# A change to a kernel

A Trainium2 kernel in raw Bass. Each change is traced through the code before it is run; then its result is given, and at the end why.

## The inputs

From the reference program:

~~~python
D_MODEL = 1024
BATCH = 1
SEQ = 256
DEPTH = 2
CHUNK = 64
Q_BLOCK = 128
ROPE_THETA = 500000.0
HEAD_DIM = 64
MLA_HEADS = 8
DIFF_HEADS = 4
FOX_HEADS = 4
D_MIX = (MLA_HEADS + DIFF_HEADS + FOX_HEADS) * HEAD_DIM
MLA_Q_RANK = 384
MLA_KV_RANK = 256
MLA_NOPE = 64
MLA_ROPE = 32
MLA_V = HEAD_DIM
DIFF_QK = HEAD_DIM // 2
DIFF_V = HEAD_DIM
DIFF_ROT = DIFF_QK // 4
DIFF_W = DIFF_HEADS * HEAD_DIM
FOX_W = FOX_HEADS * HEAD_DIM
IN_SPLITS = (MLA_Q_RANK, MLA_KV_RANK, MLA_ROPE,
             DIFF_W, DIFF_W, DIFF_W,
             FOX_W, FOX_W, FOX_W, FOX_HEADS)
IN_COLS = MLA_Q_RANK + MLA_KV_RANK + MLA_ROPE + 3 * DIFF_W + 3 * FOX_W + FOX_HEADS
N_EXPERTS = 16
N_GROUPS = 4
GROUP_SIZE = N_EXPERTS // N_GROUPS
TOP_K = 2
D_EXPERT = 512
DEEPNORM_ALPHA = (2 * DEPTH) ** 0.25
DEEPNORM_BETA = (8 * DEPTH) ** -0.25
LN_EPS = 1e-5
RMS_EPS = 1e-6
NEG_INF = -1e30
F32 = jnp.float32
D_FF = 2816
FFN_RESIDUAL = 0.5
SSD_HEADS = 16
SSD_HEAD_DIM = 64
SSD_GROUPS = 2
WINDOW = 128
def setup_inputs(seed=0):
    out = dict(first_inputs(seed))
    for name, value in second_inputs(seed + 1).items():
        if name != "x":
            out[name + "_2"] = value
    return out
def setup_inputs(seed=0):
    import zlib
    import numpy as np
    out = dict(_drawn_inputs(seed))
    spreads = {}
    factors = {'mla_q_norm_g': 8.0,
     'mla_kv_norm_g': 3.213,
     'diff_lam_k1': 3.323,
     'diff_subln_g': 2.715,
     'mem_norm_2': 7.332,
     'mem_knorm_2': 8.0,
     'ssd_conv_b_2': 3.858,
     'attn_bqkv_2': 4.569,
     'attn_qnorm_2': 7.84,
     'attn_knorm_2': 8.0,
     'attn_sinks_2': 18.825,
     'attn_bo_2': 4.142,
     'xattn_norm_2': 8.0,
     'xattn_qnorm_2': 8.0}
    for name, (base, spread) in spreads.items():
        noise = np.random.default_rng([zlib.crc32(name.encode()), seed]).standard_normal(out[name].shape)
        drawn = base * np.exp(spread * noise) if base else spread * noise
        out[name] = jnp.asarray(drawn.astype(out[name].dtype))
    for name, factor in factors.items():
        out[name] = (out[name] * factor).astype(out[name].dtype)
    return out
~~~

## The kernel

This version passes the check below. Parts that the changes do not touch are left out, as marked.

~~~python
from collections import Counter, namedtuple
from dataclasses import dataclass
from contextlib import ExitStack
import math
import numpy as np
import concourse.bass as bass
from concourse import mybir
F32 = mybir.dt.float32
F32R = mybir.dt.float32r
I32 = mybir.dt.int32
ACT = mybir.ActivationFunctionType
ALU = mybir.AluOpType
AXX = mybir.AxisListType.X
D, T, DEPTH, HD = 1024, 256, 2, 64
F, NE, FE = 2816, 16, 512
CW = 2048
NS, NR = 3, 3
# ... lines 18 to 46 left out
    hi = (np.asarray(x, np.float32).view(np.uint32) & 0xFFFFF000).view(np.float32)
# ... lines 48 to 108 left out
    return sum(c for _, c in ROWS[stage])
def plan_moving(K, N, wide=512):
    out = []
    for n0 in range(0, N, wide):
# ... lines 113 to 116 left out
            out.append((n0, w, k0, min(per, kt - k0)))
    return out
def pack_moving(W, wide=512):
# ... lines 120 to 125 stand in the diff
    return np.stack([g, u], axis=1).reshape(-1)
def pack_down(W, f):
    return W[f * 128:(f + 2) * 128].reshape(2, 128, -1).transpose(1, 0, 2).reshape(-1)
# ... lines 129 to 142 left out
def pack_experts(G, U, W):
    nf = FE // 128
    return [pack_quad(G[f // nf], U[f // nf], f % nf - f % 2, f % 2) if kind == "gu" else pack_down(W[f // nf], f % nf)
            for kind, f in plan_experts()]
def sizes_moving(K, N, wide=512):
    return [w * n for _, w, _, n in plan_moving(K, N, wide)]
WZ = 352
STREAM = []
# ... lines 151 to 157 stand in the diff
           ("ssd_xbc", [CW] * 6), ("ssd_z", sizes_moving(D, D + 16, WZ)), ("pool_in", sizes_moving(D, D)),
           ("pool_w", [CW]), ("out_pool", sizes_moving(D, D)), ("out_ssd", sizes_moving(D, D)),
           ("xwq0", sizes_moving(D, D)), ("xwo0", sizes_moving(D, D)), ("ffn20", [CW] * len(plan_gated(F // 128))),
           ("ffn11", [CW] * len(plan_gated(F // 128))), ("wkv", sizes_moving(D, 512)), ("wq1", sizes_moving(D, 512)), ("wq2", sizes_moving(D, 512)),
           ("wo_1", sizes_moving(512, D)), ("wo_2", sizes_moving(512, D)),
           ("xwq1", sizes_moving(D, D)), ("xwo1", sizes_moving(D, D)), ("ffn21", [CW] * len(plan_gated(F // 128)))]
def pack_weights(i):
    out = {}
    for l in range(DEPTH):
# ... lines 167 to 170 left out
        for n in ("dq", "dk"):
            cols[n] = cols[n].reshape(D, 4, 2, 32).transpose(0, 2, 1, 3).reshape(D, 256)
        for n in ("fq", "fk"):
            cols[n] = cols[n].reshape(D, 2, 2, 64).transpose(0, 2, 1, 3).reshape(D, 256)
        w_in = np.concatenate([cols[n] for n in IN_ORDER], axis=1)
# ... lines 176 to 182 stand in the diff
            wi = i[n + "_wi_2"][l]
            out[f"{n}{l}"] = pack_gated(wi[:, :F], wi[:, F:], i[n + "_wo_2"][l])
        out[f"xwq{l}"] = pack_moving(i["xattn_wq_2"][l])
        out[f"xwo{l}"] = pack_moving(i["xattn_wo_2"][l])
    out["mem_wkv"] = pack_moving(i["mem_wkv_2"])
# ... lines 188 to 191 left out
    even, odd = x[:, 0::2].reshape(D, 768), x[:, 1::2].reshape(D, 768)
# ... lines 193 to 239 left out
Mark = namedtuple("Mark", "sem value")
# ... lines 241 to 246 left out
class Clerk:
# ... lines 248 to 254 left out
    def tick(self, *keys, sem=None, by=1):
        sem = sem or self.name
        self.n[sem] += by
        for key in keys:
            self.K.at[key] = Mark(sem, self.n[sem])
        return self.K.sem[sem], by
# ... lines 261 to 263 left out
    def need(self, *keys):
        out = []
        for key in keys:
            if key is None or self.dry:
                continue
            if isinstance(key, list):
                out += self.need(*key)
                continue
            sem, value = key if isinstance(key, Mark) else self.K.at[key]
            if value > self.seen.get(sem, 0):
                self.seen[sem] = value
                out.append((self.K.sem[sem], value))
        return out
    def end(self, stage):
        self.K.at["end", stage, self.name] = self.last
    def chunk(self, name):
        i = self.chunks
        assert self.K.chunks[i][0] == name, (self.K.chunks[i], name)
        self.chunks += 1
        return i
# ... lines 284 to 289 left out
        after = Counter(c.n)
# ... lines 291 to 331 left out
    for _ in steps:
# ... lines 333 to 355 left out
def bc(ap, axis, n):
    ap = ap.unsqueeze(axis)
    shape = list(ap.shape)
    shape[axis] = n
    return ap.broadcast_to(shape)
def r3(ap, b):
    return ap.rearrange("p (a b) -> p a b", b=b)
def even_odd(ap, w):
    return ap.rearrange("p (s b d) -> p b s d", b=2, d=w)
PAIRS = [(0, 1), (2, 3)]
# ... lines 366 to 373 left out
class Kernel:
    def __init__(self, nc, ctx, d):
        self.nc, self.d = nc, d
        def sb(name, n, dt=F32):
            return ctx.enter_context(nc.sbuf_tensor(name, [128, n], dt))
        self.stage = [sb(f"stage{i}", CW // 2) for i in range(2 * NS)]
        self.hi = [sb(f"hi{i}", CW, F32R) for i in range(NR)]
        self.lo = [sb(f"lo{i}", CW, F32R) for i in range(NR)]
        self.thi = sb("thi", 8 * T, F32R)
        self.tlo = sb("tlo", 8 * T, F32R)
# ... lines 384 to 397 left out
        self.bank = [ctx.enter_context(nc.psum_tensor(f"bank{i}", [128, 512], F32)) for i in range(8)]
        names = ("pe", "act", "dve", "pool", "hi", "lo", "used", *(f"ld{i}" for i in range(2 * NS)),
                 "d_const", "d_mask", "d_x", "d_x1", "d_rw", "d_row", "d_ln", "d_late", "d_out")
        self.sem = {n: ctx.enter_context(nc.semaphore("s_" + n)) for n in names}
        self.at = {}
        self.ident = self.c("ident")
# ... lines 404 to 431 left out
    def room(self, at, n, count=None):
        if count is None:
            return self.scr[:, at:at + n]
        return [self.scr[:, at + i * n:at + (i + 1) * n] for i in range(count)]
# ... lines 436 to 446 left out
    def split_act(self, a, c):
        i = c.splits
        c.splits += 1
        if i >= len(self.chunks):
            return
        n = self.chunks[i][2]
        for p, (x, y) in enumerate(((0, n // 2), (n // 2, n))):
            for w in c.need(("ld", i, p), ("used", i - NR) if i >= NR else None):
                a.wait_ge(*w)
            a.activation(self.hi[i % NR][:, x:y], self.stage[(2 * i + p) % (2 * NS)][:, :y - x], ACT.Copy).then_inc(
                *c.tick(("hi", i, p), sem="hi"))
    def split_dve(self, v, c):
        i = c.splits
        c.splits += 1
        if i >= len(self.chunks):
            return
        n = self.chunks[i][2]
        for p, (x, y) in enumerate(((0, n // 2), (n // 2, n))):
            for w in c.need(("ld", i, p), ("hi", i, p), ("used", i - NR) if i >= NR else None):
                v.wait_ge(*w)
            v.tensor_tensor(self.lo[i % NR][:, x:y], self.stage[(2 * i + p) % (2 * NS)][:, :y - x],
                            self.hi[i % NR][:, x:y].bitcast(F32), ALU.subtract).then_inc(
                *c.tick(("lo", i, p), sem="lo"))
    def pieces(self, c, name, Kd, N, wide=512):
        kt = Kd // 128
        turn = 0
        for n0, w, k0, n in plan_moving(Kd, N, wide):
            c.chunk(name)
            yield turn, n0, w, k0 + n == kt
            turn += k0 + n == kt
    def moving_pe(self, t, c, S, name, Kd, N, ready, free, src=None, turned=False, pairs=PAIRS, wide=512, quarters=None):
        thi, tlo = src or (self.thi, self.tlo)
        np_ = len(pairs)
        kt = Kd // 128
        turn = 0
        for n0, w, k0, n in plan_moving(Kd, N, wide):
# ... lines 483 to 485 left out
            full = k0 + n == kt
# ... lines 487 to 492 left out
            def part(js, tts):
                for j in js:
                    for tt in tts:
                        xs = slice((k0 + j) * T + tt * 128, (k0 + j) * T + tt * 128 + 128)
                        ws = slice(j * w, (j + 1) * w)
# ... lines 498 to 511 left out
                m.then_inc(*c.tick(("used", i), *([(S, name, "mm", turn, 1)] if full else []), sem="used"))
            elif early:
# ... lines 514 to 517 left out
                m.then_inc(*c.tick(("used", i), *([(S, name, "mm", turn, tt) for tt in range(2)] if full else []),
                                   sem="used"))
            elif full:
                part(range(n), [0]).then_inc(*c.tick((S, name, "mm", turn, 0)))
                part(range(n), [1]).then_inc(*c.tick(("used", i), (S, name, "mm", turn, 1), sem="used"))
            else:
                part(range(n), range(2)).then_inc(*c.tick(("used", i), sem="used"))
            yield
            turn += full
    def pair_pe(self, t, c, S, name, f, bank, ready, free, turned=False):
        i = c.chunk(name)
        hi, lo = self.hi[i % NR], self.lo[i % NR]
        for x in c.need(("hi", i, 1), ("lo", i, 1), free, None if turned else ready):
            t.wait_ge(*x)
        def part(s, ks):
            out = self.bank[bank][:, s * T:(s + 1) * T]
            for k in ks:
                ws = slice((s * 8 + k) * 128, (s * 8 + k + 1) * 128)
# ... lines 536 to 547 left out
        part(1, range(8)).then_inc(*c.tick(("used", i), (S, "prod", f), sem="used"))
    def quad_pe(self, t, c, S, name, f, ready, free):
        i = c.chunk(name)
        hi, lo = self.hi[i % NR], self.lo[i % NR]
        for x in c.need(("hi", i, 1), ("lo", i, 1), free if f % 2 == 0 else None, ready):
            t.wait_ge(*x)
        for j in range(2):
            for s in range(2):
                out = self.bank[4 + (f - f % 2 + j) % 4][:, s * T:(s + 1) * T]
                for kk in range(4):
                    k = 4 * (f % 2) + kk
                    ws = slice(kk * 512 + (2 * s + j) * 128, kk * 512 + (2 * s + j + 1) * 128)
# ... lines 560 to 563 left out
        m.then_inc(*c.tick(("used", i), *([(S, "prod", f - 1), (S, "prod", f)] if f % 2 else []), sem="used"))
    def turn_pe(self, t, c, S, tag, src, kts, ready, free, b0=4, strip=None):
        strip = strip or (lambda tt, k: src(tt)[:, k * 128:(k + 1) * 128])
        for n, k0 in enumerate(range(0, kts, 2)):
            kk = min(2, kts - k0)
            bank = self.bank[b0 + n % 4]
            for w in c.need(ready, free[n]):
                t.wait_ge(*w)
            for j in range(kk):
                for tt in range(2):
                    m = t.transpose(bank[:, j * T + tt * 128:j * T + tt * 128 + 128],
                                    strip(tt, k0 + j), self.ident)
            m.then_inc(*c.tick((S, tag, "tp", n)))
    def turn_act(self, a, c, S, tag, kts, scale=None, free=None, hi=None, b0=4):
        hi = self.thi if hi is None else hi
# ... lines 579 to 590 left out
    def turn_dve(self, v, c, S, tag, kts, scale=None, free=None, hi=None, lo=None, b0=4):
        hi = self.thi if hi is None else hi
        lo = self.tlo if lo is None else lo
# ... lines 594 to 609 left out
    def turned(S, tag, kts=8):
        return [(S, tag, "lo", n) for n in range((kts + 1) // 2)]
# ... lines 612 to 626 left out
        for tt in range(2):
# ... lines 628 to 632 left out
        for tt in range(2):
# ... lines 634 to 646 left out
        for tt in range(2):
# ... lines 648 to 671 left out
        for tt in range(2):
            self.rms_act(a, c, S, ("n", tt), src[tt], 1, D, ready[tt], 64 + 8 * tt, junk)
    def rms_x_dve(self, v, c, S, src, out):
        for tt in range(2):
# ... lines 676 to 681 left out
        for tt in range(2):
# ... lines 683 to 690 left out
    def heads_pe(self, t, c, S, tag, src, n, width, ready, banks, free):
        for m, part in enumerate(self.blocks(n)):
            bank = self.bank[banks[m % len(banks)]]
            for w in c.need(ready, (S, tag, "ev", m - len(banks)) if m >= len(banks) else free[m]):
                t.wait_ge(*w)
            for j, (i, tt) in enumerate(part):
                ins = t.transpose(bank[0:width, j * 128:(j + 1) * 128], src(tt, i), self.ident)
            ins.then_inc(*c.tick((S, tag, "tp", m)))
    def heads_act(self, a, c, S, tag, n, width, dst, banks, p0=0, free=None):
        for m, part in enumerate(self.blocks(n)):
            if m % 2 == 0:
                for w in c.need((S, tag, "tp", m), free):
                    a.wait_ge(*w)
                i0 = part[0][0] * T
                a.activation(dst[p0:p0 + width, i0:i0 + len(part) * 128],
                             self.bank[banks[m % len(banks)]][0:width, :len(part) * 128], ACT.Copy).then_inc(
                    *c.tick((S, tag, "ev", m)))
    def heads_dve(self, v, c, S, tag, n, width, dst, banks, p0=0, free=None):
        for m, part in enumerate(self.blocks(n)):
            if m % 2:
                for w in c.need((S, tag, "tp", m), free):
                    v.wait_ge(*w)
                i0 = part[0][0] * T
                v.tensor_copy(dst[p0:p0 + width, i0:i0 + len(part) * 128],
                              self.bank[banks[m % len(banks)]][0:width, :len(part) * 128]).then_inc(
                    *c.tick((S, tag, "ev", m)))
    def heads(self, S, tag, n):
        return [(S, tag, "ev", m) for m in range(len(self.blocks(n)))]
# ... lines 719 to 726 left out
    def strips_act(self, a, c, S, tag, dst, bank, free=None):
# ... lines 728 to 730 left out
    def strips_dve(self, v, c, S, tag, dst, bank, free=None):
        for w in c.need((S, tag, "tp"), free):
            v.wait_ge(*w)
        v.tensor_copy(dst[:, 0:2 * T], self.bank[bank][:, :]).then_inc(*c.tick((S, tag, "ev")))
# ... lines 735 to 744 left out
    def attention_pe(self, t, c, S, units, ready, free, sc, pt, lean=False, order=None):
# ... lines 746 to 789 left out
    def attention_dve(self, v, c, S, units, pt, st2=None, lean=False, order=None):
# ... lines 791 to 858 left out
    def attention_act(self, a, c, S, units, sc, pt, order=None):
        for u, p in order or self.parts(len(units)):
# ... lines 861 to 874 left out
            elif p == 3:
                for w in c.need((S, "pT", u, 0), (S, "o", u - 2) if u > 1 else None):
                    a.wait_ge(*w)
                a.activation(pt[u % 2][:, 0:512], self.bank[4][:, :], ACT.Copy).then_inc(*c.tick((S, "pt", u, 0)))
            yield
    def gated_pe(self, t, c, S, name, plan, ready, turned, free4, free0, aside=None, quad=False):
        nf = max(f for k, f in plan if k == "gu") + 1
        for kind, f in plan:
# ... lines 883 to 900 left out
            for tt in range(2):
                for j, half in [(j, h) for h in range(2) for j in range(2)] if last else [(j, h) for j in range(2) for h in range(2)]:
                    at = ((f + j) % 4) * T + tt * 128
                    xs = slice(at, at + 128)
                    ws = slice(j * D + half * 512, j * D + half * 512 + 512)
# ... lines 906 to 911 left out
            m.then_inc(*c.tick(("used", i), (S, "down", f), (S, "sum", 1, 1), sem="used"))
# ... lines 913 to 917 left out
    def gated_act(self, a, c, S, name, plan, at, gate=False, aside=None, quad=False, factor=None):
        sil, val = self.room(at, T, 4), self.room(at + 4 * T, T, 4)
        for kind, f in plan:
# ... lines 921 to 924 left out
            for f in self.strips_then(f, quad, factor):
# ... lines 926 to 933 left out
                a.activation(self.ahi[:, sl], val[f % 4], ACT.Copy).then_inc(*c.tick((S, "ahi", f)))
            if aside:
                aside(f)
    def gated_pool(self, g, c, S, plan, at, gate, aside=None):
# ... lines 938 to 945 left out
    def gated_dve(self, v, c, S, name, plan, at, gate=False, aside=None, quad=False, factor=None):
# ... lines 947 to 975 left out
    def add_dve(self, v, c, S, name, pair_turn, bias=None, split=True):
        turn, n0, w, full = pair_turn
# ... lines 978 to 981 left out
        for tt in range(2):
# ... lines 983 to 992 left out
        for _ in self.pieces(c, name, D, D):
# ... lines 994 to 998 left out
        for tt in range(2):
# ... lines 1000 to 1017 left out
        for tt in range(2):
# ... lines 1019 to 1026 left out
    def turn_rows_pe(self, t, c, S, tag, src, ready, free):
        for tt in range(2):
            for n in range(4):
# ... lines 1030 to 1034 left out
                m.then_inc(*c.tick((S, tag, "tp", n)))
    def raw_turn_pe(self, t, c, S, before, free):
        for n in range(4):
# ... lines 1038 to 1043 left out
            m.then_inc(*c.tick((S, "n", "tp", n)))
# ... lines 1045 to 1049 left out
        for tt in range(2):
            self.half_means_dve(v, c, S, tt)
    def begin_act(self, a, c):
        for _ in range(NR - 1):
# ... lines 1054 to 1056 left out
        xs = self.mixer_rooms()["y"]
        for tt in range(2):
# ... lines 1059 to 1069 left out
    def before_mixer(self, l):
        return ("in", "lnin", self.mixer_rooms()["y"]) if l == 0 else (f"moe{l - 1}", "ln2_0", self.moe_rooms(l - 1)["y"])
    def mixer_rooms(self):
# ... lines 1073 to 1079 stand in the diff
        R["rt"] = [R["att"][1][:, 0:512], R["att"][1][:, 512:1024]]
        R["rt_late"] = [self.gb_[:, 1664:1920], self.room(at + 10240, 256)]
        R["lb"] = [proj[tt][:, 0:512] for tt in range(2)]
        R["o_mla"] = self.room(q_at, 512, 2)
        R["o_diff"] = [self.gb_[:, 1152 + 256 * tt:1408 + 256 * tt] for tt in range(2)]
# ... lines 1085 to 1087 left out
    def col(proj, tt, n):
        return proj[tt][:, IN_AT[n]:IN_AT[n] + IN_PARTS[n]]
    def mixer_units(self, l, S):
        R = self.mixer_rooms()
        qT, kT, fqT, fkT, lb = (R[n] for n in ("qT", "kT", "fqT", "fkT", "lb"))
        col = lambda tt, i: self.col(R["proj"], tt, i)
        cum = [self.st[:, 8:12], self.st[:, 12:16]]
        def unit(tt, heads, out, m, kT_, qT_, place, **kw):
            nk = 128 * (tt + 1)
            two = 2 if "lam" in kw else 1
            h0, ng = heads[0] // two, len(heads) // two
# ... lines 1099 to 1130 left out
        def vals(src, h0, two=1):
            return lambda j, k: src(k)[:, (h0 + j // two) * 64:(h0 + j // two + 1) * 64]
        units = []
        for tt, hs in ((0, range(8)), (1, range(4)), (1, range(4, 8))):
            units.append(unit(tt, list(hs), R["o_diff"], 128, kT, qT,
                              lambda h: (32 * (h // 2), 32 * (h // 2) + 32, h % 2 * T), scale=32 ** -0.5, lam=self.lam[:, 2:3],
                              ready=[(S, "dq", "ev"), (S, "dk", "ev")],
                              v=vals(lambda k: col(k, "dv"), hs[0] // 2, 2)))
        for tt in (0, 1):
            units.append(unit(tt, list(range(4)), R["o_fox"], 384, fkT, fqT,
                              lambda h: (64 * (h // 2), 64 * (h // 2) + 64, h % 2 * T), per=2, scale=0.125, shift=cum[tt],
                              ready=[(S, "fq", "ev"), (S, "fk", "ev"), (S, "cum"), (S, "lb")],
# ... lines 1143 to 1149 stand in the diff
            (2, 0), None, (2, 1), (3, 0), None, (2, 2), (3, 1), None,
            (2, 3), None, (3, 2), (2, 4), None, (3, 3), (4, 0), None, (4, 1), None, None, (3, 4), (4, 2), (4, 3), None,
            (4, 4), None, (5, 0), (5, 1), (6, 0), (5, 2), (6, 1), (5, 3), None, (6, 2), (5, 4), (7, 0), None, None, (7, 1),
            (6, 3), None, (7, 2), (6, 4), None, (7, 3), None, None, (7, 4), None, None]
    ORDER, BESIDE = placed(PLAN)
    def diff_squares_act(self, a, c, S, o):
        for tt in range(2):
            self.rms_act(a, c, S, ("dn", tt), o[tt], 4, 64, (S, "o", 2), 80 + 8 * tt, self.gb_[:, 1088:1152])
    def diff_means_dve(self, v, c, S):
        for tt in range(2):
            self.rms_dve(v, c, S, ("dn", tt), 4, 64, 1e-6, 80 + 8 * tt)
    def diff_pow(self, g, c, S):
        for tt in range(2):
            self.rms_pool(g, c, S, ("dn", tt), 4, 80 + 8 * tt)
    def diff_scaled_dve(self, v, c, l, S, o):
        lam_init = 0.8 - 0.6 * math.exp(-0.3 * l)
        for tt in range(2):
            x, col = r3(o[tt], 64), 80 + 8 * tt
            for w in c.need((S, ("dn", tt), "r")):
                v.wait_ge(*w)
            v.tensor_tensor(x, x, bc(self.st[:, col + 4:col + 8], 2, 64), ALU.mult).then_inc(*c.tick())
            for w in c.need(c.last):
# ... lines 1172 to 1181 stand in the diff
        for w in c.need("const" if l == 0 else joined(before)):
            t.wait_ge(*w)
        self.ln_turn_pe(t, c, S, "x", before, src, [None] * 4)
        x = self.turned(S, "x")
        for i, _ in enumerate(self.moving_pe(t, c, S, wi_a, D, 1024, x, [(None, None)] * 2, turned=True)):
# ... lines 1187 to 1189 left out
        two = [(6, 7)]
        def side():
# ... lines 1192 to 1204 left out
            self.turn_pe(t, c, S, "q", lambda tt: col(tt, "cq"), 3, (S, "lat", 0), [(S, "cum"), (S, "lb")], b0=6)
            yield
# ... lines 1207 to 1225 stand in the diff
            yield from self.moving_pe(t, c, S, wo_b, 512, D, ob, [ob], (self.thi[:, 4 * T:], self.tlo[:, 4 * T:]), pairs=two, quarters=0)
        mixed(self.attention_pe(t, c, S, self.mixer_units(l, S), None, [ev(wi_a, 0), ev(wi_a, 1),
# ... lines 1228 to 1237 left out
        for tt in range(2):
# ... lines 1239 to 1245 left out
        for tt in range(2):
            self.logits_pe(t, c, l, tt, 1)
        run(wo)
        c.end(S)
# ... lines 1250 to 1256 stand in the diff
        xT = R["att"][0], R["att"][1]
        for n in range(4):
            for w in c.need((S, "x", "tp", n)):
# ... lines 1260 to 1265 left out
            a.activation(self.thi[:, n * 512:(n + 1) * 512], xT[n // 2][:, n % 2 * 512:n % 2 * 512 + 512], ACT.Copy).then_inc(
                *c.tick((S, "x", "hi", n)))
        if l == 0:
            for w in c.need("masks"):
                a.wait_ge(*w)
            a.activation(self.maskr[:, :], self.room(2 * D, 640), ACT.Copy).then_inc(*c.tick())
        def proj_in(name, n_cols, c0):
            for turn, n0, w, full in self.pieces(c, name, D, n_cols):
                self.split_act(a, c)
                if full:
                    for x in c.need((S, name, "mm", turn, 0)):
                        a.wait_ge(*x)
                    a.activation(proj[0][:, c0 + n0:c0 + n0 + w], self.bank[(6 if c0 else PAIRS[turn][0])][:, :w],
                                 ACT.Copy).then_inc(*c.tick((S, name, "ev", turn, 0)))
# ... lines 1280 to 1284 left out
        for i, _ in enumerate(proj_in(wi_a, 1024, 0)):
# ... lines 1286 to 1299 left out
        def side():
# ... lines 1301 to 1321 left out
            for turn, n0, w, full in self.pieces(c, uq, 384, 768):
                self.split_act(a, c)
                for tt in range(2):
                    for x in c.need((S, uq, "mm", turn, tt)):
                        a.wait_ge(*x)
# ... lines 1327 to 1349 stand in the diff
            for _ in self.pieces(c, wo_b, 512, D):
                self.split_act(a, c)
# ... lines 1352 to 1357 left out
        for _ in self.pieces(c, wo_a, 512, D):
# ... lines 1359 to 1365 left out
    def rope(self, v, c, rt, x, H, half, cos, sin, after, *done):
        n = H * 2 * half
        t1, t2 = rt[0][:, :n], rt[1][:, :n]
        v4 = lambda y: y.rearrange("p (h s f) -> p h s f", s=2, f=half)
        co, si = (bc(bc(y, 1, 2), 1, H) for y in (cos, sin))
        x4 = x.rearrange("p h (s f) -> p h s f", s=2)
        for w in c.need(after, c.last):
            v.wait_ge(*w)
        v.tensor_tensor(v4(t1), x4, co, ALU.mult).then_inc(*c.tick())
        v.tensor_tensor(v4(t2), x4, si, ALU.mult).then_inc(*c.tick())
        for w in c.need(c.last):
            v.wait_ge(*w)
        v.tensor_tensor(x4[:, :, 0, :], v4(t1)[:, :, 0, :], v4(t2)[:, :, 1, :], ALU.subtract).then_inc(*c.tick())
        v.tensor_tensor(x4[:, :, 1, :], v4(t1)[:, :, 1, :], v4(t2)[:, :, 0, :], ALU.add).then_inc(*c.tick(*done))
# ... lines 1380 to 1386 left out
        for tt in range(2):
# ... lines 1388 to 1415 left out
            v.wait_ge(*w)
        v.tensor_scalar(ang, ang, pi, -pi, ALU.min, ALU.max).then_inc(*c.tick((S, "angle2")))
# ... lines 1418 to 1424 stand in the diff
        lam_init = 0.8 - 0.6 * math.exp(-0.3 * l)
        for w in c.need("const" if l == 0 else None):
# ... lines 1427 to 1438 left out
        rot = [(self.cos[:, tt * 20:tt * 20 + 16], self.sin[:, tt * 20:tt * 20 + 16],
                self.cos[:, tt * 20 + 16:tt * 20 + 20], self.sin[:, tt * 20 + 16:tt * 20 + 20]) for tt in range(2)]
        def proj_in(name, n_cols, c0):
            for turn, n0, w, full in self.pieces(c, name, D, n_cols):
                self.split_dve(v, c)
                if full:
                    for x in c.need((S, name, "mm", turn, 1)):
                        v.wait_ge(*x)
                    v.tensor_copy(proj[1][:, c0 + n0:c0 + n0 + w], self.bank[(7 if c0 else PAIRS[turn][1])][:, :w]).then_inc(
# ... lines 1448 to 1459 left out
        for i, _ in enumerate(proj_in(wi_a, 1024, 0)):
# ... lines 1461 to 1485 left out
        def side():
# ... lines 1487 to 1515 left out
            for b in range(2):
                v.scalar_tensor_tensor(r3(R["lb"][b], T)[0:4], bc(self.bank[7][0:4, 0:T], 1, 2), -8.0,
                                       bc(self.ident[0:4, 2 * b:2 * b + 2], 2, T), ALU.mult, ALU.mult).then_inc(
                    *c.tick((S, "lb")))
            self.turn_dve(v, c, S, "q", 3, hi=self.ahi, lo=self.alo, b0=6)
# ... lines 1521 to 1558 stand in the diff
            for turn, n0, w, full in self.pieces(c, wo_b, 512, D):
                self.split_dve(v, c)
                for _ in range(3):
                    yield
                for tt in range(2):
                    for x in c.need((S, wo_b, "mm", turn, tt)):
                        v.wait_ge(*x)
                    v.scalar_tensor_tensor(y[tt][:, n0:n0 + w], self.x(tt)[:, n0:n0 + w], ALPHA, self.bank[6 + tt][:, :w],
                                           ALU.mult, ALU.add).then_inc(*c.tick((S, wo_b, "ev", turn, tt)))
# ... lines 1568 to 1573 left out
        for turn, n0, w, full in self.pieces(c, wo_a, 512, D):
# ... lines 1575 to 1593 left out
        S = f"mix{l}"
        R = self.mixer_rooms()
# ... lines 1596 to 1613 left out
    def router_gains_dve(self, v, c, l):
        S, R = f"moe{l}", self.moe_rooms(l)
        wr = r3(self.rw, 16)
        for i, gb in enumerate("gb"):
# ... lines 1618 to 1620 left out
            v.tensor_tensor(R["wgb"][:, :, i, :], wr, bc(self.vecs[:, at:at + 8], 2, 16), ALU.mult).then_inc(*c.tick((S, "wgb")))
    def router_sums_pe(self, t, c, l):
        S, R = f"moe{l}", self.moe_rooms(l)
# ... lines 1624 to 1629 left out
        S, R = f"moe{l}", self.moe_rooms(l)
# ... lines 1631 to 1635 left out
    def router_turn_pe(self, t, c, l, half, tt):
        S, M = f"moe{l}", f"mix{l}"
        y = self.mixer_rooms()["y"]
        for n in (2 * half, 2 * half + 1):
# ... lines 1640 to 1644 left out
            if tt:
                m.then_inc(*c.tick((S, "yT", "tp", n), (S, "yT", "read", 1)))
            elif n == 3:
                m.then_inc(*c.tick((S, "yT", "read", 0)))
    def router_copy(self, e, c, l, n):
        S, R = f"moe{l}", self.moe_rooms(l)
# ... lines 1651 to 1653 left out
        if c.name == "act":
            e.activation(dst, src, ACT.Copy).then_inc(*c.tick((S, "yT", n)))
# ... lines 1656 to 1658 left out
        S, R, M = f"moe{l}", self.moe_rooms(l), f"mix{l}"
# ... lines 1660 to 1668 left out
        R = {"es": self.room(0, 2048), "xT": self.room(2048, 8 * T), "mm": self.room(4096, D, 2)}
# ... lines 1670 to 1690 left out
    def moe_pe(self, t, c, l):
        S, R = f"moe{l}", self.moe_rooms(l)
# ... lines 1693 to 1701 left out
        if l == DEPTH - 1:
            self.turn_pe(t, c, S, "mm", lambda tt: R["mm"][tt], 8, joined(S), [None] * 4)
            for _ in self.moving_pe(t, c, S, "mem_wkv", D, 2 * D, self.turned(S, "mm"), [(joined(S), joined(S))] * 2,
                                    turned=True):
                pass
        c.end(S)
    def moe_act(self, a, c, l):
        S, R = f"moe{l}", self.moe_rooms(l)
# ... lines 1710 to 1713 left out
        for tt in range(2):
            for w in c.need((f"mix{l}", "x", tt)):
                a.wait_ge(*w)
            a.activation(R["xhi"][tt], self.x(tt), ACT.Copy).then_inc(*c.tick((S, "xhi", tt)))
        arms(a, c, self.flag[0:1, 0:1], (S, "flag"), lambda: self.compact_act(a, c, l), lambda: self.dense_act(a, c, l), S)
        if l == DEPTH - 1:
# ... lines 1720 to 1722 left out
            for turn, n0, w, full in self.pieces(c, "mem_wkv", D, 2 * D):
# ... lines 1724 to 1726 left out
                for tt in range(2):
                    if n0 == D and tt == 0:
                        self.rms_x_act(a, c, "ffn10", [self.x(0), self.x(1)], self.xs(S), self.memk[:, 0:D])
                    if n0 < D:
                        for x in c.need((S, "mem_wkv", "mm", turn, tt)):
                            a.wait_ge(*x)
                        a.activation(R["mk"][tt][:, n0:n0 + w], self.bank[PAIRS[turn % 2][tt]][:, :w], ACT.Copy).then_inc(
# ... lines 1734 to 1738 left out
        S, R = f"moe{l}", self.moe_rooms(l)
# ... lines 1740 to 1747 left out
    def first_max(self, v, c, mx, out, x, order, n):
# ... lines 1749 to 1753 left out
        v.tensor_tensor(r3(out, n), r3(x, n), bc(mx, 2, n), ALU.is_equal).then_inc(*c.tick())
        for w in c.need(c.last):
            v.wait_ge(*w)
        v.tensor_tensor(r3(out, n), r3(out, n), bc(order, 1, 2), ALU.mult).then_inc(*c.tick())
# ... lines 1758 to 1762 left out
        v.tensor_tensor(r3(out, n), r3(out, n), bc(mx, 2, n), ALU.is_equal).then_inc(*c.tick())
    def moe_dve(self, v, c, l):
        S, R = f"moe{l}", self.moe_rooms(l)
# ... lines 1766 to 1781 left out
        for tt in range(2):
# ... lines 1783 to 1789 left out
        v.tensor_tensor(r3(bi, 16), r3(sc, 16), bc(self.row("moe", "rb"), 1, 2), ALU.add).then_inc(*c.tick())
        for w in c.need(c.last):
            v.wait_ge(*w)
        b4, pairs = r3(bi, 4), R["pairs"]
# ... lines 1794 to 1805 left out
        for tt in range(2):
# ... lines 1807 to 1845 left out
        for tt in range(2):
# ... lines 1847 to 1852 left out
        for turn, n0, w, full in self.pieces(c, "mem_wkv", D, 2 * D):
# ... lines 1854 to 1866 left out
        S, R = f"moe{l}", self.moe_rooms(l)
# ... lines 1868 to 1878 left out
        S, R = f"moe{l}", self.moe_rooms(l)
# ... lines 1880 to 1909 left out
        S, R = f"moe{l}", self.moe_rooms(l)
# ... lines 1911 to 1913 left out
        for tt in range(2):
# ... lines 1915 to 1928 left out
        S, R = f"moe{l}", self.moe_rooms(l)
# ... lines 1930 to 1933 left out
        S, R = f"moe{l}", self.moe_rooms(l)
# ... lines 1935 to 1947 left out
        for tt in range(2):
# ... lines 1949 to 1958 left out
        S, R = f"moe{l}", self.moe_rooms(l)
# ... lines 1960 to 1964 left out
    def compact_pe(self, t, c, l):
        S, R = f"moe{l}", self.moe_rooms(l)
# ... lines 1967 to 1983 left out
        for tt in range(2):
# ... lines 1985 to 1992 left out
        for kind, f in plan_experts():
# ... lines 1994 to 1996 left out
            if kind == "d":
# ... lines 1998 to 2005 left out
                for j in range(2):
                    xs = slice((p % 4) * T + j * C, (p % 4) * T + (j + 1) * C)
                    for half in range(2):
                        ws = slice(j * D + half * 512, j * D + half * 512 + 512)
# ... lines 2010 to 2013 left out
                m.then_inc(*c.tick(("used", i), (V, "down", p), sem="used"))
# ... lines 2015 to 2019 left out
            for kk in range(4):
# ... lines 2021 to 2023 left out
                xs, ws = slice(k * 512 + g * C, k * 512 + (g + 1) * C), slice(kk * 512, (kk + 1) * 512)
# ... lines 2025 to 2027 left out
            m.then_inc(*c.tick(("used", i), *([(V, "prod", p)] if f % 2 else []), sem="used"))
# ... lines 2029 to 2054 left out
        S, R = f"moe{l}", self.moe_rooms(l)
# ... lines 2056 to 2092 left out
        S, R = f"moe{l}", self.moe_rooms(l)
# ... lines 2094 to 2161 left out
        for tt in range(2):
# ... lines 2163 to 2180 left out
        gain, before = self.FFN[S]
        free = self.freed(before)
# ... lines 2183 to 2209 left out
        gain, before = self.FFN[S]
# ... lines 2211 to 2228 left out
        gain, before = self.FFN[S]
# ... lines 2230 to 2251 left out
        for tt in range(2):
# ... lines 2253 to 2282 left out
        S, before, wq, wo = f"cross{l}", ("ssd", "swa")[l], f"xwq{l}", f"xwo{l}"
        q, qT, P, pt = self.cross_rooms()
        free = self.freed(before)
        self.raw_turn_pe(t, c, S, before, free[4:])
        n_lo = self.turned(S, "n")
        def heads(n):
            self.heads_pe(t, c, S, ("h", n), lambda tt, i: q[tt][:, (4 * n + i) * 128:(4 * n + i + 1) * 128], 4, 128,
                          [(S, wq, "ev", n, tt) for tt in range(2)], (4 + 2 * n, 5 + 2 * n), n_lo[2 * n:2 * n + 2])
        for i, _ in enumerate(self.moving_pe(t, c, S, wq, D, D, n_lo, [free[0:2], free[2:4]], turned=True)):
# ... lines 2292 to 2294 left out
        for tt in range(2):
# ... lines 2296 to 2304 left out
        for tt in range(2):
# ... lines 2306 to 2312 left out
        for tt in range(2):
# ... lines 2314 to 2335 left out
        def heads(n):
            for w in c.need((S, ("h", n), "tp", 0)):
                a.wait_ge(*w)
            for i in range(2):
                a.activation(qT[:, (4 * n + i) * T:(4 * n + i + 1) * T], self.bank[4 + 2 * n][:, i * T:(i + 1) * T], ACT.Copy,
                             scale=self.vec(f"xqn{l}", i)).then_inc(*c.tick((S, ("h", n), "ev", 0)))
# ... lines 2342 to 2379 left out
        def heads(n):
            for w in c.need((S, ("h", n), "tp", 1)):
                v.wait_ge(*w)
            for i in range(2):
                v.tensor_scalar(qT[:, (4 * n + 2 + i) * T:(4 * n + 3 + i) * T], self.bank[5 + 2 * n][:, i * T:(i + 1) * T],
                                self.vec(f"xqn{l}", i), None, ALU.mult).then_inc(*c.tick((S, ("h", n), "ev", 1)))
# ... lines 2386 to 3227 left out
def program(nc, d, out):
    with ExitStack() as ctx:
        K = Kernel(nc, ctx, d)
# ... lines 3231 to 3264 left out
~~~

## The check

Each version is built for the chip and then run in the instruction-level simulator with its race detector on. The run must end, and the outputs must be finite and agree with the reference within bounds. A version can fail by a data race, a semaphore race, a deadlock, NaN or inf, wrong values, a read of memory that it has not written, or a refusal by the build. The simulator fills memory that was never written with NaN and refuses most reads of bytes that still belong to an earlier tile. The race detector takes semaphore waits and drains, with what follows from them, as order. Queue order serves between TensorE's matmuls and transposes, except in the row-tile case below; on another engine it does not order a compute instruction's write after an earlier compute instruction's read, whatever the distance. It also counts as data races, when nothing orders them, two engines on one PSUM bank and 32-partition quadrant, reads included; two matmuls from different row tiles of one tiling mode into one bank and quadrant; and two Pool instructions in which different Q7 cores both read or both write the same 16 partitions, the cores being counted from each operand's start partition. A wait on an engine's compute instruction covers its earlier compute instructions. Most reads of SBUF or PSUM bytes last written under another tensor's name are refused, padding included.

## Change 1, to the kernel above

~~~diff
--- before.py
+++ after.py
@@ -120,6 +120,8 @@
     K, N = W.shape
     return [W[k0 * 128:(k0 + n) * 128, n0:n0 + w].reshape(n, 128, w).transpose(1, 0, 2).reshape(-1)
             for n0, w, k0, n in plan_moving(K, N, wide)]
+def pack_still(W):
+    return W.reshape(2, 128, 4, 128).transpose(1, 2, 0, 3).reshape(-1)
 def pack_pair(G, U, f):
     g = G[:, f * 128:(f + 1) * 128].reshape(-1, 128, 128).transpose(1, 0, 2)
     u = U[:, f * 128:(f + 1) * 128].reshape(-1, 128, 128).transpose(1, 0, 2)
@@ -151,7 +153,7 @@
 for _l in range(DEPTH):
     STREAM += [(f"wi_a{_l}", sizes_moving(D, 1024)), (f"wi_b{_l}", sizes_moving(D, 1024)),
                (f"wi_c{_l}", sizes_moving(D, IN_COLS - 2048)), (f"uq{_l}", sizes_moving(384, 768)),
-               (f"ukv{_l}", sizes_moving(256, 1024)), (f"wo_b{_l}", sizes_moving(512, D)),
+               (f"ukv{_l}", [1024] + sizes_moving(256, 512)), (f"wo_b{_l}", sizes_moving(512, D)),
                (f"wo_a{_l}", sizes_moving(512, D)),
                (f"exp{_l}", [CW] * len(plan_experts()))]
 STREAM += [("mem_wkv", sizes_moving(D, 2 * D)), ("ffn10", [CW] * len(plan_gated(F // 128))),
@@ -176,7 +178,8 @@
         out[f"wi_a{l}"], out[f"wi_b{l}"] = pack_moving(w_in[:, :1024]), pack_moving(w_in[:, 1024:2048])
         out[f"wi_c{l}"] = pack_moving(w_in[:, 2048:])
         out[f"uq{l}"] = pack_moving(i["mla_w_uq"][l])
-        out[f"ukv{l}"] = pack_moving(i["mla_w_ukv"][l])
+        kv = i["mla_w_ukv"][l].reshape(256, 8, 2, 64)
+        out[f"ukv{l}"] = [pack_still(kv[:, :, 0].reshape(256, 512)), *pack_moving(kv[:, :, 1].reshape(256, 512))]
         out[f"wo_a{l}"], out[f"wo_b{l}"] = pack_moving(i["w_out"][l][:512]), pack_moving(i["w_out"][l][512:])
         out[f"exp{l}"] = pack_experts(i["exp_w_gate"][l], i["exp_w_up"][l], i["exp_w_down"][l])
         for n in ("ffn1", "ffn2"):
@@ -1073,7 +1076,7 @@
         q_at = 2 * IN_COLS
         at = q_at + 4096
         proj = self.room(0, IN_COLS, 2)
-        R = {"proj": proj, "q": self.room(q_at, 768, 2), "kf": self.room(q_at + 1536, 768, 2),
+        R = {"proj": proj, "q": self.room(q_at, 768, 2),
              "v": self.room(q_at + 3072, 512, 2), "att": self.room(at, 1024, 4),
              "qT": self.room(at + 4096, 8 * T), "kT": self.room(at + 6144, 8 * T),
              "fqT": self.room(at + 8192, 2 * T), "fkT": self.room(at + 9216, 2 * T), "y": self.room(at + 8192, D, 2)}
@@ -1143,7 +1146,7 @@
                               v=vals(lambda k: col(k, "fv"), 0)))
         for tt, hs in ((0, range(8)), (1, range(4)), (1, range(4, 8))):
             units.append(unit(tt, list(hs), R["o_mla"], 128, kT, qT, lambda h: (0, 96, h * T), scale=96 ** -0.5,
-                              ready=[self.heads(S, "hq", 8), self.heads(S, "hk", 8)],
+                              ready=[self.heads(S, "hq", 8), *[(S, "hk", "ev", n) for n in range(6)]],
                               v=vals(lambda k: R["v"][k], hs[0])))
         return units
     PLAN = [(0, 0), None, (0, 1), (1, 0), None, (0, 2), (1, 1), None, (0, 3), (1, 2), None, (0, 4), (1, 3), None, (1, 4), None,
@@ -1172,10 +1175,26 @@
                 v.wait_ge(*w)
             v.scalar_tensor_tensor(x, x, 1.0 - lam_init, bc(self.row("mla", "subln"), 1, 4),
                                    ALU.mult, ALU.mult).then_inc(*c.tick((S, "dn", tt)))
+    def keys_pe(self, t, c, S, name, ready, free):
+        i = c.chunk(name)
+        hi, lo = self.hi[i % NR], self.lo[i % NR]
+        for w in c.need(("hi", i, 1), ("lo", i, 1), ready, free):
+            t.wait_ge(*w)
+        for b in range(2):
+            for s in (2 * b, 2 * b + 1):
+                out = self.bank[6 + b][:, s % 2 * T:(s % 2 + 1) * T]
+                for k in range(2):
+                    ws, xs = slice((2 * s + k) * 128, (2 * s + k + 1) * 128), slice(k * T, (k + 1) * T)
+                    t.matmul(out, hi[:, ws], self.thi[:, xs], start=(k == 0), stop=False)
+                    t.matmul(out, hi[:, ws], self.tlo[:, xs], start=False, stop=False)
+                    m = t.matmul(out, lo[:, ws], self.thi[:, xs], start=False, stop=(k == 1))
+            m.then_inc(*c.tick((S, "hk", "mm", b), *([("used", i)] if b else []), sem="used" if b else None))
+    def keys_out(self, kT, b, odd):
+        return r3(kT, T)[0:64, 4 * b + odd:4 * b + odd + 3:2, :], r3(self.bank[6 + b][64 * odd:64 * odd + 64, :], T)
     def mixer_pe(self, t, c, l):
         S, (before, ln, src) = f"mix{l}", self.before_mixer(l)
         R = self.mixer_rooms()
-        proj, q, kf = R["proj"], R["q"], R["kf"]
+        proj, q = R["proj"], R["q"]
         col = lambda tt, i: self.col(proj, tt, i)
         wi_a, wi_b, wi_c, uq, ukv, wo_b, wo_a = (f"{n}{l}" for n in ("wi_a", "wi_b", "wi_c", "uq", "ukv", "wo_b", "wo_a"))
         ev = lambda name, turn: [(S, name, "ev", turn, tt) for tt in range(2)]
@@ -1207,19 +1226,22 @@
             yield from self.moving_pe(t, c, S, uq, 384, 768, self.turned(S, "q", 3), [self.turned(S, "q", 3)],
                                       (self.ahi, self.alo), pairs=two)
             self.turn_pe(t, c, S, "kv", lambda tt: col(tt, "ckv"), 2, (S, "lat", 1), ev(uq, 1), b0=6)
-            yield
-            for i, _ in enumerate(self.moving_pe(t, c, S, ukv, 256, 1024, self.turned(S, "kv", 2),
-                                                 [[self.turned(S, "kv", 2), (S, uq, "ev", 1, 1)]], pairs=two)):
-                yield
-                if i == 0:
-                    yield
-                    yield
-            self.heads_pe(t, c, S, "hq", lambda tt, h: q[tt][:, h * 96:(h + 1) * 96], 8, 96, (S, "qroped"), (6, 7), ev(ukv, 1))
-            yield
-            self.heads_pe(t, c, S, "hk", lambda tt, h: kf[tt][:, h * 96:(h + 1) * 96], 8, 96,
-                          ev(ukv, 0) + ev(ukv, 1), (6, 7), self.heads(S, "hq", 8)[2:])
-            yield
-            self.turn_pe(t, c, S, "ob", None, 4, [(S, "dn", 0), (S, "dn", 1), (S, "o", 4)], self.heads(S, "hk", 8)[2:], b0=6,
+            for w in c.need((S, "kroped"), ev(uq, 1)):
+                t.wait_ge(*w)
+            for tt in range(2):
+                m = t.transpose(self.bank[7][0:32, tt * 128:(tt + 1) * 128], col(tt, "kr"), self.ident)
+            m.then_inc(*c.tick((S, "kr", "tp")))
+            yield
+            kv, keys = self.turned(S, "kv", 2), [(S, "hk", "ev", n) for n in range(6)]
+            self.keys_pe(t, c, S, ukv, kv, keys[0:2])
+            yield
+            yield
+            yield
+            yield from self.moving_pe(t, c, S, ukv, 256, 512, kv, [[keys[2:4], keys[4:6]]], pairs=two)
+            self.heads_pe(t, c, S, "hq", lambda tt, h: q[tt][:, h * 96:(h + 1) * 96], 8, 96, (S, "qroped"), (6, 7), ev(ukv, 0))
+            yield
+            yield
+            self.turn_pe(t, c, S, "ob", None, 4, [(S, "dn", 0), (S, "dn", 1), (S, "o", 4)], self.heads(S, "hq", 8)[2:], b0=6,
                          strip=lambda tt, k: R["o_diff" if k < 2 else "o_fox"][tt][:, k % 2 * 128:k % 2 * 128 + 128])
             yield
             ob = self.turned(S, "ob", 4)
@@ -1250,7 +1272,7 @@
     def mixer_act(self, a, c, l):
         S, (before, ln, src) = f"mix{l}", self.before_mixer(l)
         R = self.mixer_rooms()
-        proj, q, kf, qT, kT = (R[n] for n in ("proj", "q", "kf", "qT", "kT"))
+        proj, q, qT, kT = (R[n] for n in ("proj", "q", "qT", "kT"))
         wi_a, wi_b, wi_c, uq, ukv, wo_b, wo_a = (f"{n}{l}" for n in ("wi_a", "wi_b", "wi_c", "uq", "ukv", "wo_b", "wo_a"))
         for w in c.need("const" if l == 0 else joined(before)):
             a.wait_ge(*w)
@@ -1327,23 +1349,28 @@
                     a.activation(q[tt][:, n0:n0 + w], self.bank[6 + tt][:, :w], ACT.Copy).then_inc(*c.tick((S, uq, "ev", turn, tt)))
                 yield
             self.turn_act(a, c, S, "kv", 2, b0=6)
-            yield
-            for turn, n0, w, full in self.pieces(c, ukv, 256, 1024):
-                self.split_act(a, c)
-                for tt in range(2):
-                    h0 = n0 // 128
-                    for x in c.need((S, ukv, "mm", turn, tt), (S, "kroped")):
-                        a.wait_ge(*x)
-                    a.activation(r3(kf[tt], 96)[:, h0:h0 + 4, 0:64], r3(self.bank[6 + tt][:, :w], 128)[:, :, 0:64],
-                                 ACT.Copy).then_inc(*c.tick((S, ukv, "k", turn, tt)))
-                yield
-                if turn == 0:
-                    self.diff_squares_act(a, c, S, R["o_diff"])
-                    yield
-                    yield
+            for w in c.need((S, "kr", "tp")):
+                a.wait_ge(*w)
+            a.activation(r3(kT, T)[64:96, 0:4, :], bc(self.bank[7][0:32, 0:T], 1, 4), ACT.Copy).then_inc(*c.tick((S, "hk", "ev", 0)))
+            yield
+            c.chunk(ukv)
+            self.split_act(a, c)
+            for b in range(2):
+                for w in c.need((S, "hk", "mm", b)):
+                    a.wait_ge(*w)
+                a.activation(*self.keys_out(kT, b, 0), ACT.Copy).then_inc(*c.tick((S, "hk", "ev", 2 + 2 * b)))
+            yield
+            self.diff_squares_act(a, c, S, R["o_diff"])
+            yield
+            yield
+            c.chunk(ukv)
+            self.split_act(a, c)
+            for w in c.need((S, ukv, "mm", 0, 0)):
+                a.wait_ge(*w)
+            a.activation(R["v"][0], self.bank[6][:, :], ACT.Copy).then_inc(*c.tick((S, ukv, "ev", 0, 0)))
+            yield
             self.heads_act(a, c, S, "hq", 8, 96, qT, (6, 7))
             yield
-            self.heads_act(a, c, S, "hk", 8, 96, kT, (6, 7))
             yield
             self.turn_act(a, c, S, "ob", 4, hi=self.thi[:, 4 * T:], b0=6)
             yield
@@ -1418,7 +1445,7 @@
     def mixer_dve(self, v, c, l):
         S, (before, ln, src) = f"mix{l}", self.before_mixer(l)
         R = self.mixer_rooms()
-        proj, q, kf, vv, qT, kT, y = (R[n] for n in ("proj", "q", "kf", "v", "qT", "kT", "y"))
+        proj, q, vv, qT, kT, y = (R[n] for n in ("proj", "q", "v", "qT", "kT", "y"))
         col = lambda tt, i: self.col(proj, tt, i)
         row = lambda n: self.row("mla", n)
         wi_a, wi_b, wi_c, uq, ukv, wo_b, wo_a = (f"{n}{l}" for n in ("wi_a", "wi_b", "wi_c", "uq", "ukv", "wo_b", "wo_a"))
@@ -1521,38 +1548,39 @@
             scaled(1, "ckv", "kvg", 72)
             for tt in range(2):
                 cm, sm, _, _ = rot[tt]
-                self.rope(v, c, R["rt_late"], col(tt, "kr").unsqueeze(1), 1, 16, cm, sm, None)
-                for x in c.need(c.last):
-                    v.wait_ge(*x)
-                v.tensor_copy(r3(kf[tt], 96)[:, :, 64:96], bc(col(tt, "kr"), 1, 8)).then_inc(*c.tick((S, "kroped")))
+                self.rope(v, c, R["rt_late"], col(tt, "kr").unsqueeze(1), 1, 16, cm, sm, None, (S, "kroped"))
             yield
             for _ in self.pieces(c, uq, 384, 768):
                 self.split_dve(v, c)
                 yield
             self.turn_dve(v, c, S, "kv", 2, b0=6)
-            yield
-            for turn, n0, w, full in self.pieces(c, ukv, 256, 1024):
-                self.split_dve(v, c)
-                if turn == 0:
-                    for tt in range(2):
-                        cm, sm, _, _ = rot[tt]
-                        self.rope(v, c, R["rt_late"], r3(q[tt], 96)[:, :, 64:96], 8, 16, cm, sm,
-                                  [(S, uq, "ev", n, tt) for n in range(2)], (S, "qroped"))
-                for tt in range(2):
-                    h0 = n0 // 128
-                    for x in c.need((S, ukv, "k", turn, tt)):
-                        v.wait_ge(*x)
-                    v.tensor_copy(r3(vv[tt], 64)[:, h0:h0 + 4, :], r3(self.bank[6 + tt][:, :w], 128)[:, :, 64:128]).then_inc(
-                        *c.tick((S, ukv, "ev", turn, tt)))
-                yield
-                if turn == 0:
-                    self.diff_means_dve(v, c, S)
-                    yield
-                    self.diff_scaled_dve(v, c, l, S, R["o_diff"])
-                    yield
+            for w in c.need((S, "kr", "tp"), (S, "hk", "ev", 0)):
+                v.wait_ge(*w)
+            v.tensor_copy(r3(kT, T)[64:96, 4:8, :], bc(self.bank[7][0:32, 0:T], 1, 4)).then_inc(*c.tick((S, "hk", "ev", 1)))
+            yield
+            c.chunk(ukv)
+            self.split_dve(v, c)
+            for tt in range(2):
+                cm, sm, _, _ = rot[tt]
+                self.rope(v, c, R["rt_late"], r3(q[tt], 96)[:, :, 64:96], 8, 16, cm, sm,
+                          [(S, uq, "ev", n, tt) for n in range(2)], (S, "qroped"))
+            for b in range(2):
+                for w in c.need((S, "hk", "mm", b)):
+                    v.wait_ge(*w)
+                v.tensor_copy(*self.keys_out(kT, b, 1)).then_inc(*c.tick((S, "hk", "ev", 3 + 2 * b)))
+            yield
+            self.diff_means_dve(v, c, S)
+            yield
+            self.diff_scaled_dve(v, c, l, S, R["o_diff"])
+            yield
+            c.chunk(ukv)
+            self.split_dve(v, c)
+            for w in c.need((S, ukv, "mm", 0, 1)):
+                v.wait_ge(*w)
+            v.tensor_copy(vv[1], self.bank[7][:, :]).then_inc(*c.tick((S, ukv, "ev", 0, 1)))
+            yield
             self.heads_dve(v, c, S, "hq", 8, 96, qT, (6, 7))
             yield
-            self.heads_dve(v, c, S, "hk", 8, 96, kT, (6, 7))
             yield
             self.turn_dve(v, c, S, "ob", 4, hi=self.thi[:, 4 * T:], lo=self.tlo[:, 4 * T:], b0=6)
             yield
~~~

### Trace

1. Hunks in order.
   - `pack_still` is new: host packing of a 256x512 matrix.
   - `STREAM` for `ukv` becomes `[1024] + sizes_moving(256, 512)`.
   - `pack_weights` splits `mla_w_ukv` into a key half and a value half.
   - `mixer_rooms` drops `kf`; the other offsets in that dictionary stay.
   - The MLA units' `ready` names `(S, "hk", "ev", 0..5)`.
   - `keys_pe` and `keys_out` are new: banks 6 and 7, `thi`, `tlo`, `kT`, semaphores `pe` and `used`.
   - PE side: the `kr` transposes go to bank 7, then keys, values in one turn, `hq`, `ob`; the `hk` transposes go.
   - ACT side: the `kr` copy to `kT[64:96]`, even heads, `v[0]`.
   - DVE side: the second `kr` copy, odd heads, `v[1]`; the copy of `kr` into `kf` goes.

2. Packing. `reshape(2,128,4,128).transpose(1,2,0,3)` gives partition p, then s, k, column, so block (s, k) starts at column `(2*s+k)*128`. `keys_pe` reads `(2 * s + k) * 128`, which agrees. The old code took each head's 128 columns as 0:64 key and 64:128 value; `reshape(256, 8, 2, 64)` makes the same split. Block s holds head 2s in output rows 0:64 and head 2s+1 in rows 64:128.

3. Chunk counts. The old 256x1024 plan had two chunks of 512x2 = 1024. The new list is 1024 plus one `plan_moving(256, 512)` chunk of 1024. PE calls `c.chunk` once in `keys_pe` and once in `moving_pe`. ACT and DVE each call `c.chunk(ukv)` twice, with one split each time. Two everywhere.

4. Key matmuls. For b=0, s=0: bank 6 columns 0:256, k=0 with `start`, six matmuls, the last with `stop`. Then s=1: columns 256:512. Does the second `start` destroy the first sum? The Trainium skill's PSUM page says it clears the bits of the bank and quadrants, not the data; the s=0 group is already finished, so nothing is lost. For b=1: s=2 and s=3 in bank 7. Output is [128,256] from a 128x128 stationary and a 128x256 moving operand, 512 fp32 filling one bank. `thi[:, k*T:(k+1)*T]` is the layout `j * T + tt * 128` that `turn_pe` makes.

5. `keys_out`. b=0, odd=0: heads `0:3:2` = 0, 2 from rows 0:64. b=0, odd=1: heads 1, 3 from rows 64:128. b=1, odd=1: `5:8:2` = 5, 7. Both operands are [64, 2, 256]. ACT reads quadrants 0 and 1 of a bank while DVE reads quadrants 2 and 3. Is this a bank conflict? The skill's PSUM page reports that different quadrants of one bank run clean, and the check counts bank and quadrant. ACT and DVE may read PSUM; GpSimd and DMA do not touch it here. The write moves rows 64:128 to 0:64, start partitions on quadrant edges.

6. `kr`. The transpose puts [128,32] into `bank[7][0:32, tt*128:...]`, filling 0:256. It waits `(S, "kroped")`, which the last add of each rope call sets; the second call overwrites the mark, so it covers both halves and the earlier subtract. `ev(uq, 1)` frees bank 7. The `kv` turn has `kts=2`, so n=0 only, bank 6: no clash. ACT reads bank 7 quadrant 0 after `"kr","tp"`; DVE reads the same quadrant only after `(S, "hk", "ev", 0)`, so the two are ordered. Both broadcasts are [32,4,256] sources for heads 0:4 and 4:8. All eight heads get rows 64:96, and step 5 gives rows 0:64, so the 96 rows the scores use are all written.

7. Does the early write into `kT` hit the diff scores? The diff units read `kT` columns 0:2T on all four 32-row strips, and ACT now writes `kT[64:96]` over 0:4T before `diff_squares_act`. Call the side segment holding the `kv` turn A. In old and new ACT code alike `diff_squares_act` is in segment A+2 and waits `(S, "o", 2)`. ACT's own copy for unit 2, p=3, must precede that output. Numbering the `None` slots of `PLAN`, (2,0) stands before the 7th and (2,3) before the 10th. If A+2 were 9 or less, ACT would wait on an output needing its own later copy, and the passing version, with the same alignment, would hang. So A is at least 8, and the 8th slot follows (2,0), (2,1). Part 0 is taken as the scores; their body is left out. PE therefore has unit 2's scores in its queue ahead of the `kr` transposes, and a wait on `"kr","tp"` covers PE's earlier instructions. ACT writes after that wait; DVE waits on it too. The old writes of `kT` for `dk` were awaited by those same scores. Ordered.

8. PSUM hand-over to keys. `keys_pe` waits `kv` lo: `turn_act` and `turn_dve` have then read bank 6, as lo is formed from the bank and hi. `keys[0:2]` frees bank 7 after both `kr` readers. Its `("hi", i, 1)` and `("lo", i, 1)` cover part 0 on the same counters. For b=0 the increment is on `pe`; for b=1 on `used`, which only PE raises, as in `pair_pe`. ACT and DVE wait on each b separately, so bank 6 is read while PE fills bank 7.

9. Values. `free` is `[[keys[2:4], keys[4:6]]]`: bank 6 awaits ev 2 and 3, bank 7 awaits ev 4 and 5. `need` recurses into lists. The old call also gave a list inside that pair. One turn gives `"mm",0,0` and `"mm",0,1`; ACT copies bank 6 to `R["v"][0]`, DVE bank 7 to `v[1]`, both [128,512], columns h*64 as `vals` expects. ACT is the new writer of `v[0]`; it waits `joined(before)` (or const) at stage start.

10. `hq` and `ob`. `heads_pe` takes `free[0]` = ACT's value copy for bank 6 and `free[1]` = DVE's for bank 7. Sixteen transposes make four blocks; blocks 2 and 3 wait ev 0 and 1. PE has thereby also seen both value copies before the MLA units. `ob` uses hq ev 2 for bank 6 and ev 3 for bank 7, the last users once `hk` is gone. Matches.

11. Removed waits and deadlock. The old `hk` transposes carried waits on `ukv` copies; step 10 replaces them, and units wait on six `hk` events. PE segments run kv+kr, keys, two empty, values, hq, empty, ob; ACT and DVE have the same sequence: kv+kr, keys, squares or means, an empty or scaled segment, values, hq, empty, ob. `hq` stays where it was. ACT and DVE wait on PE work of the same segment; PE waits on their earlier segment. The `split` in the keys segment needs the preceding chunk's `used`, already issued. DVE's rope before its key copies needs only ACT's `uq` copies, made earlier. No cycle appears.

12. `kf` remains in none of the printed changed functions. Uses of `(S, "hk", ...)`, `ev(ukv, 1)` or `kf` in the left-out lines cannot be read; the verdict does not assume any.

13. Weighing. No fault survives. The riskiest access is ACT's early write of `kT[64:96, 0:4T]`; `for w in c.need((S, "kr", "tp"))` orders it behind the diff scores. Remaining doubts are the hidden attention body and acceptance of the stepped slice in `keys_out`. The forecast is a pass.

Verdict before the run: it passes the check (chance of passing: 86 in 100).

### Result

The version passed the check. It also gave the right result on a Trainium2 chip.

## Why change 1 passed

A near version failed with a data race:

~~~text
PsumBankConflict: PSUM bank conflict (core 0): PE WRITE(bank7) and the earlier Activation READ(bank7) both use PSUM bank 7, partitions 0-31, and nothing orders them: the earlier instruction is Activation instruction #80 and engine PE is only synchronized with Activation instructions through #79.
Prior Instruction I-31885 : ACT Activation wait:S[s_used]>=11 out=[dt.float32@scr_set+5704:[[19240, 128], [1, 256]]] in=[dt.float32@bank7_set:[[512, 128], [1, 256]], 0, 1, 0] func=ActivationFunctionType.Copy  update:S[s_act]++1
[cut]
~~~

From that version to this one:

~~~diff
--- before.py
+++ after.py
@@ -1227,5 +1227,5 @@
                                       (self.ahi, self.alo), pairs=two)
             self.turn_pe(t, c, S, "kv", lambda tt: col(tt, "ckv"), 2, (S, "lat", 1), ev(uq, 1), b0=6)
-            for w in c.need((S, "kroped")):
+            for w in c.need((S, "kroped"), ev(uq, 1)):
                 t.wait_ge(*w)
             for tt in range(2):
@@ -1555,5 +1555,5 @@
                 yield
             self.turn_dve(v, c, S, "kv", 2, b0=6)
-            for w in c.need((S, "kr", "tp")):
+            for w in c.need((S, "kr", "tp"), (S, "hk", "ev", 0)):
                 v.wait_ge(*w)
             v.tensor_copy(r3(kT, T)[64:96, 4:8, :], bc(self.bank[7][0:32, 0:T], 1, 4)).then_inc(*c.tick((S, "hk", "ev", 1)))
~~~

The place most likely to break was bank 7. The `kr` transposes write `self.bank[7][0:32, ...]`, which ACT has just read for the second `uq` turn. In the near version PE waited only for `(S, "kroped")` there. The `kv` turn before it did pass `ev(uq, 1)`, but `turn_pe` takes `free[n]` and `kts` is 2, so n=0 alone was waited on: the tt=0 copy out of bank 6.

The message fits exactly. Its ACT copy writes scr+5704, 256 wide. `IN_COLS` is 2212, so `q_at` is 4424, `q[1]` starts at 5192, and n0=512 gives 5704. Instruction #80 is therefore the tt=1 copy from bank 7; #79, which PE had covered, is likely its tt=0 twin. Adding `ev(uq, 1)` to `c.need((S, "kroped"), ev(uq, 1))` makes PE wait for both.

The deciding rule is in the message and on the PSUM skill page: two engines on one bank and 32-partition quadrant need ordering. That page reports a hardware error for a TensorE write against a ScalarE read at the same time. Whether the near version would collide on the chip was not run; the final version gave the right result there.

The trace in hindsight. Step 6 decided it: it names `ev(uq, 1)` as what frees bank 7, and counts the `kv` turn as n=0 in bank 6. It does not spell out that `free[n]` there yields the tt=0 mark alone, which is why the extra wait is indispensable. Step 13 ranks the `kT` write as riskiest, while the near failure was in PSUM.

One clause of step 11 is too broad: "PE waits on their earlier segment" fails for `hq`, where blocks 2 and 3 wait on `ev` 0 and 1, which ACT and DVE make in that same segment, as step 10 says. ACT and DVE copy blocks 0 and 1 before they wait for blocks 2 and 3, so no cycle follows.

Step 7 rests on the left-out attention body and on the earlier version passing; its slot counts hold: (2,0) precedes the 7th `None`, (2,3) the 10th. Step 10's four blocks rest on the left-out `blocks`. The result settles the doubts over the stepped slice in `keys_out` and the early write into `kT`.

To carry over. When a change adds a PE write into a PSUM bank that another engine has just evacuated, check that a wait covers the last read of that very bank. A list passed as `free` and indexed by `n` may supply one entry only.
